# A change to a kernel

A Trainium2 kernel in Tile. Each change is traced through the code before it is run; then its result is given, and at the end why.

## The inputs

From the reference program:

~~~python
D_MODEL = 2048
BATCH = 1
SEQ = 512
DEPTH = 1
CTX_LEN = 256
GRID_W = 64
MIX_WIDTH = D_MODEL
MLSTM_HEAD_DIM = 128
MLSTM_HEADS = (MIX_WIDTH // 2) // MLSTM_HEAD_DIM
MLSTM_WIDTH = MLSTM_HEADS * MLSTM_HEAD_DIM
MLSTM_CHUNK = 128
DIFF_V_DIM = 128
DIFF_QK_DIM = DIFF_V_DIM // 2
DIFF_HEADS = (MIX_WIDTH - MLSTM_WIDTH) // DIFF_V_DIM
DIFF_WIDTH = DIFF_HEADS * DIFF_V_DIM
ROPE_FREQS = DIFF_QK_DIM // 4
ROPE_BASE = 10000.0
Q_BLOCK = 128
D_FF = 5632
CONV_W = 3
N_MOD = 6
EPS = 1e-6
OFF_MQ = 0
OFF_MK = MLSTM_WIDTH
OFF_MV = 2 * MLSTM_WIDTH
OFF_MO = 3 * MLSTM_WIDTH
OFF_MG = 4 * MLSTM_WIDTH
OFF_DQ = OFF_MG + 4 * MLSTM_HEADS
OFF_DK = OFF_DQ + DIFF_HEADS * 2 * DIFF_QK_DIM
OFF_DV = OFF_DK + DIFF_HEADS * 2 * DIFF_QK_DIM
IN_COLS = OFF_DV + DIFF_WIDTH
kernel_name = "hybrid_mlstm_diffattn_convffn_dit_block"
~~~

The reference program's inputs, by name, type and shape:

~~~text
x: float32 [1, 512, 2048]
c: float32 [1, 2048]
ctx: float32 [1, 256, 2048]
c_ctx: float32 [2048]
w_mod: float32 [1, 2048, 12288]
b_mod: float32 [1, 12288]
g_pre_mix: float32 [1, 2048]
g_post_mix: float32 [1, 2048]
w_in: float32 [1, 2048, 7200]
b_gate: float32 [1, 4, 8]
conv_qk_w: float32 [1, 3, 2048]
conv_qk_b: float32 [1, 2048]
g_mlstm: float32 [1, 1024]
lambda_q1: float32 [1, 64]
lambda_k1: float32 [1, 64]
lambda_q2: float32 [1, 64]
lambda_k2: float32 [1, 64]
g_diff: float32 [1, 128]
w_out: float32 [1, 2048, 2048]
g_pre_ffn: float32 [1, 2048]
g_post_ffn: float32 [1, 2048]
w_up: float32 [1, 2048, 11264]
conv_ffn_w: float32 [1, 3, 11264]
conv_ffn_b: float32 [1, 11264]
w_down: float32 [1, 5632, 2048]
~~~

## The kernel

This version passes the check below. Parts that the changes do not touch are left out, as marked.

~~~python
from contextlib import ExitStack
import concourse.bass as bass
import concourse.tile as tile
from concourse import mybir
F32 = mybir.dt.float32
F32R = mybir.dt.float32r
AF = mybir.ActivationFunctionType
ALU = mybir.AluOpType
AX = mybir.AxisListType
PSUM = bass.MemoryType.PSUM
DRAM = bass.MemoryType.DRAM
P = 128
D = 2048
KT = 16
TL = 512
TC = 256
TA = TL + TC
NH = 8
DFF = 5632
NFF = DFF // P
EPS = 1e-6
LAM_INIT = 0.8 - 0.6
QS = 64 ** -0.5
KS = 128 ** -0.5
MQ, MK, MV, MO, DQ, DK, DV = 0, 8, 16, 24, 32, 40, 48
MG = 56
FIRST = [MQ, MQ + 1, MQ + 2, MQ + 3, MO, MO + 1, MO + 2, MO + 3, DQ, DQ + 1, DQ + 2, DQ + 3]
BLOCKS = [1, 1, 2, 3, 3, 3, 3]
MIXG = [[0, 1, 2, 3], [8, 9, 10, 11], [4, 5, 12, 13], [6, 7, 14, 15]]
def _cols(layout):
    off = 0
    out = {}
    for n, w in layout:
        out[n] = (off, off + w)
        off += w
    return out, off
COLS, NCOLS = _cols([
    ("c2", 32), ("bA", 32), ("gpm", 16), ("bB", 64), ("gB", 48),
    ("bg", 1), ("cqk", 64), ("gml", 8), ("gdf", 1), ("lam", 256),
])
TABS, NTABS = _cols([
# ... lines 42 to 45 left out
class Prog:
    def __init__(self, tc, I, out):
        self.tc, self.nc, self.I, self.out = tc, tc.nc, I, out
        self.pin = False
        self.ntick = 0
        self.later = []
        self.queues = ([], [])
    def mm(self, *a, **k):
        return self.pe(self.nc.tensor.matmul(*a, **k))
    def tr(self, out, in_, ident):
        return self.pe(self.nc.tensor.transpose(out, in_, ident))
    def pe(self, ins):
        if self.pin:
            self.tc.keep_in_program_order(ins)
        return ins
    def tick(self):
        if not self.pin:
            return
        self.ntick += 1
        while self.later and self.later[0][0] <= self.ntick:
            self.later.pop(0)[1]()
        q = self.queues[self.ntick % 2]
        if q and next(q[0], True):
            q.pop(0)
    def defer(self, n, fn):
        if self.pin:
            self.later.append((self.ntick + n, fn))
        else:
            fn()
    def slot(self, name, dt=F32):
        return self.p_slot.tile([P, 512], dt, tag="slot", name=name)
    def load_w(self, src, n, act=False):
# ... lines 78 to 80 left out
        for j in range(n // 512):
            if j % 2 == 0:
                w = min(1024, n - j * 512)
                raw = self.p_raw.tile([P, 1024], F32, tag="raw", name="raw")
                self.nc.sync.dma_start(raw[:, :w], src[:, j * 512:j * 512 + w])
            if act:
                hi, lo = bh[:, j, :], bl[:, j, :]
            else:
                hi = self.p_w.tile([P, 512], F32R, tag="whi", name="whi")
                lo = self.p_w.tile([P, 512], F32R, tag="wlo", name="wlo")
            self.split(hi, lo, raw[:, j % 2 * 512:(j % 2 + 1) * 512])
            his.append(hi)
            los.append(lo)
        def get(o, w):
            p, q = o // 512, o % 512
            return his[p][:, q:q + w], los[p][:, q:q + w]
        return get
    def act(self, name):
        return self.p_act.tile([P, 4, 512], F32R, tag="act", name=name)
    def split(self, hi, lo, src):
        self.nc.scalar.copy(hi, src)
        self.nc.vector.tensor_tensor(lo, src, hi.bitcast(F32), ALU.subtract)
    def mm3(self, ps, whi, wlo, ahi, alo, start, stop):
        mm = self.mm
        mm(ps, whi, ahi, start=start, stop=False)
        mm(ps, whi, alo, start=False, stop=False)
        mm(ps, wlo, ahi, start=False, stop=stop)
    def setup(self, ctx):
        nc, tc, I = self.nc, self.tc, self.I
        e = ctx.enter_context
        self.p_c = e(tc.tile_pool(name="const", bufs=1))
        self.p_slot = e(tc.tile_pool(name="slots", bufs=30))
        self.p_act = e(tc.tile_pool(name="acts", bufs=8))
        self.p_raw = e(tc.tile_pool(name="raw", bufs=3))
        self.p_w = e(tc.tile_pool(name="w", bufs=4))
        self.p_s = e(tc.tile_pool(name="small", bufs=2))
        self.ps_mm = e(tc.tile_pool(name="ps_mm", bufs=2, space=PSUM))
        self.ps_cx = e(tc.tile_pool(name="ps_cx", bufs=1, space=PSUM))
        self.ps_big = e(tc.tile_pool(name="ps_big", bufs=1, space=PSUM))
        self.ps_sm = e(tc.tile_pool(name="ps_sm", bufs=3, space=PSUM))
        self.dram = e(tc.tile_pool(name="scr", bufs=1, space=DRAM))
        self.cols = self.p_c.tile([P, NCOLS], F32, name="cols")
        self.tabs = self.p_c.tile([P, NTABS], F32, name="tabs")
        nc.sync.dma_start(self.cols, I["cols"])
        nc.sync.dma_start(self.tabs, I["tabs"])
        self.ident = self.T("ident")
        self.ones = self.T("ones")
        self.mhalf = self.p_c.tile([P, 8], F32, name="mhalf")
        nc.vector.memset(self.mhalf, -0.5)
    def C(self, n):
        a, b = COLS[n]
        return self.cols[:, a:b]
    def T(self, n):
        a, b = TABS[n]
        return self.tabs[:, a:b]
    def rstd(self, dst, ss, n, scale):
        nc = self.nc
        nc.vector.tensor_scalar(dst, ss, scale, EPS, ALU.mult, ALU.add)
        nc.gpsimd.tensor_tensor(dst, dst, self.mhalf[:, :n], ALU.pow)
    def rms_bcast(self, xs, w, name):
        nc = self.nc
        def tmp(n):
            return self.p_st.tile([P, 512], F32, tag=n, name=name + n, bufs=1 if n == "racc" else 2)
        acc = tmp("racc")
        for k in range(KT):
            if k == 0:
                nc.scalar.activation(acc[:, :w], xs[0], AF.Square)
            else:
                sq = tmp("rsq")
                nc.scalar.activation(sq[:, :w], xs[k], AF.Square)
                nc.vector.tensor_tensor(acc[:, :w], acc[:, :w], sq[:, :w], ALU.add)
        n = w // P
        pss = self.ps_sm.tile([P, 512], F32, tag="sm", name=name + "_ss")
        for j in range(n):
            self.mm(pss[:, j:j + 1], acc[:, j * P:(j + 1) * P], self.ones[:, 0:1], start=True, stop=True)
        r = self.p_s.tile([P, 4], F32, tag="r4", name=name + "_r")
        self.rstd(r[:, :n], pss[:, :n], n, 1.0 / D)
        dg = tmp("rsq")
        for j in range(n):
            nc.vector.tensor_scalar(dg[:, j * P:(j + 1) * P], self.ident, r[:, j:j + 1], None, ALU.mult)
        psb = self.ps_sm.tile([P, 512], F32, tag="sm", name=name + "_b")
        self.mm(psb[:, :w], self.ones, dg[:, :w], start=True, stop=True)
        rb = tmp("rrb")
        nc.scalar.copy(rb[:, :w], psb[:, :w])
        return rb
    def mod_a(self, kt):
        nc, I = self.nc, self.I
        ps = self.ps_big.tile([P, 1024], F32, tag="big", name="mod")
        for half in range(4):
            raw = self.p_mr.tile([P, 1024], F32, tag="mraw", name="mraw")
            nc.sync.dma_start(raw, I["wmA"][kt, :, half * 1024:(half + 1) * 1024])
            for j in range(4):
                kc = half * 4 + j
                q = kc % 4
                self.mm(ps[32 * q:32 * q + 32, :256], self.csil[:, kc, :], raw[:, j * 256:(j + 1) * 256],
                                 start=kc < 4, stop=kc >= 12, skip_group_check=True, tile_position=(0, 32 * q))
        res = self.p_st.tile([P, 256], F32, tag="mres", name="mres")
        nc.scalar.copy(res[:, :256], ps[:, :256])
        pc = self.ps_cx.tile([P, 512], F32, tag="cx", name="modc")
        self.mm(pc[:, 0:2], res[:, 0:128], self.T("sel"), start=True, stop=True)
        self.mm(pc[:, 2:4], res[:, 128:256], self.T("sel"), start=True, stop=True)
        a = self.C("bA")
        nc.vector.tensor_scalar(self.modc[:, kt, 0:2], pc[:, 0:2], a[:, 2 * kt:2 * kt + 1], None, ALU.add)
        nc.vector.tensor_scalar(self.modc[:, kt, 2:4], pc[:, 2:4], self.bA1[:, kt:kt + 1],
                                self.C("gpm")[:, kt:kt + 1], ALU.add, ALU.mult)
    def modulate_in(self, kt, which, x, rb, w, hi, lo):
        nc = self.nc
        s = self.modc[:, kt, 2 + which:3 + which]
        sh = self.modc[:, kt, which:which + 1]
        nc.vector.tensor_tensor(x, x, rb[:, :w], ALU.mult)
        nc.scalar.activation(hi, x, AF.Identity, bias=sh, scale=s)
        nc.vector.tensor_scalar(x, x, s, sh, ALU.mult, ALU.add)
        nc.vector.tensor_tensor(lo, x, hi.bitcast(F32), ALU.subtract)
    def modb_steps(self):
        nc, I = self.nc, self.I
        for q in range(4):
            for cc in range(4):
                acc = self.slot("macc")
                for kg in range(4):
                    for j in range(4):
                        if j % 2 == 0:
                            raw = self.p_raw.tile([P, 1024], F32, tag="raw", name="raw")
                            nc.sync.dma_start(raw, I["wmB"][q, cc, kg, :, j * 512:(j + 2) * 512])
                        kc = kg * 4 + j
                        c = self.c1[:, kc:kc + 1]
# ... lines 206 to 208 left out
                        else:
                            nc.vector.scalar_tensor_tensor(acc, r, c, acc, ALU.mult, ALU.add)
                    if kg < 3:
                        yield
                self.defer(12, lambda q=q, cc=cc, acc=acc: self.modb_cols(q, cc, acc))
                yield
    def modb_cols(self, q, cc, acc):
        nc = self.nc
        pc = self.ps_sm.tile([P, 512], F32, tag="sm", name="modr")
        for j in range(4):
            self.mm(pc[:, j:j + 1], acc[:, j * P:(j + 1) * P], self.ones[:, 0:1], start=True, stop=True)
        ks = slice(q * 16 + cc * 4, q * 16 + cc * 4 + 4)
        r = self.mcol[:, ks]
        nc.vector.tensor_tensor(r, pc[:, :4], self.C("bB")[:, ks], ALU.add)
        if q != 1:
            gs = slice((0, 0, 1, 2)[q] * 16 + cc * 4, (0, 0, 1, 2)[q] * 16 + cc * 4 + 4)
            nc.vector.scalar_tensor_tensor(r, r, 1.0 if q == 2 else 0.0, self.C("gB")[:, gs], ALU.add, ALU.mult)
        if q in (0, 3) and cc == 3:
            self.defer(6, lambda: self.modb_row(q))
    def modb_row(self, q):
        pc = self.ps_sm.tile([P, 512], F32, tag="sm", name="modr")
        self.tr(pc[:16, :P], self.mcol[:, q * 16:q * 16 + 16], self.ident)
        t = self.p_s.tile([16, P], F32, tag="mrow", name="mrow", bufs=1)
        self.nc.vector.tensor_copy(t, pc[:16, :P])
        self.nc.gpsimd.dma_start(self.gg_d[q // 3].rearrange("(a b) -> a b", b=P), t)
    def phase_in(self):
        nc, I = self.nc, self.I
        pc = self.p_c
        self.modc = pc.tile([P, KT, 4], F32, name="modc_sb")
        self.bA1 = pc.tile([P, KT], F32, name="bA1")
        self.c1 = pc.tile([P, KT], F32, name="c1")
        self.nlam = pc.tile([P, 1], F32, name="nlam")
        self.gg_d = self.dram.tile([2, D], F32, name="gg_d")
        self.mcol = pc.tile([P, 64], F32, name="mcol")
        lam = self.C("lam").rearrange("p (a b) -> p a b", b=64)
        lt = self.slot("lt")[:, :128].rearrange("p (a b) -> p a b", b=64)
        l2 = self.p_s.tile([P, 2], F32, tag="l2", name="l2")
        nc.vector.tensor_tensor(lt, lam[:, 0::2, :], lam[:, 1::2, :], ALU.mult)
        nc.vector.reduce_sum(l2, lt, axis=AX.X)
        nc.scalar.activation(l2, l2, AF.Exp)
        nc.vector.tensor_tensor(self.nlam, l2[:, 1:2], l2[:, 0:1], ALU.subtract)
        nc.vector.tensor_scalar(self.nlam, self.nlam, -LAM_INIT, None, ALU.add)
        self.steps = self.modb_steps()
        self.nstep = 0
        self.mix = [None] * KT
        self.mix_d = self.dram.tile([KT, P, TL], F32, name="mix_d")
        self.acc_d = self.dram.tile([48, P, TL], F32, name="acc_d")
        self.acc = {}
        with self.tc.tile_pool(name="start", bufs=2) as self.p_st, \
                self.tc.tile_pool(name="mraw", bufs=4) as self.p_mr:
            self.startup()
            self.spill([b + h for h in (1, 2, 3) for b in (MQ, MO, DQ)])
            self.context()
            for base in (MQ, MO, DQ):
                self.lat_tile(base + 4)
            self.spill([b + 4 for b in (MQ, MO, DQ)])
        with self.tc.tile_pool(name="at1", bufs=1) as self.p_at1, \
                self.tc.tile_pool(name="cst", bufs=2) as self.p_cst, \
                self.tc.tile_pool(name="a3", bufs=14) as self.p_a3:
            self.attn_setup()
            self.pin = True
            self.gates_in(*self.proj(MG, True))
            self.queues[0].append(self.gates())
            for h in range(NH):
                if h >= 5:
                    for base in (MQ, MO, DQ):
                        self.lat_tile(base + h)
                elif h >= 1:
                    for base in (MQ, MO, DQ):
                        t = self.slot("accr")
                        nc.sync.dma_start(t, self.acc_d[base + h])
                        self.acc[base + h] = t
                hd = Head()
                if 0 < h < 5:
                    self.step(48)
                self.diff_q(hd, h)
                self.diff_k(hd, h, *self.proj(DK + h, True))
                self.diff_v(hd, h, *self.proj(DV + h, True))
                self.queues[1].append(self.diff_rest(hd, h))
                self.mlstm_qo(hd, h)
                self.mlstm_k(hd, h, *self.proj(MK + h, True))
                self.mlstm_v(hd, h, *self.proj(MV + h, True))
                self.queues[0].append(self.mlstm_rest(hd, h))
            self.phase_out_1()
            while self.queues[0] or self.queues[1] or self.later:
                self.tick()
            self.pin = False
    def step(self, limit):
        if self.nstep < limit:
            self.nstep += 1
            next(self.steps, None)
    def lat_tile(self, m):
        ps, _ = self.proj(m, False)
        self.acc[m] = self.slot("acc")
        self.nc.scalar.copy(self.acc[m], ps)
    def spill(self, ms):
        for m in ms:
            self.nc.gpsimd.dma_start(self.acc_d[m], self.acc.pop(m))
    def startup(self):
        nc, I = self.nc, self.I
        self.csil = self.p_st.tile([P, KT, 32], F32, name="csil", bufs=1)
        c2 = self.C("c2").rearrange("p (k j) -> p k j", j=2)
        th = self.p_st.tile([P, KT, 2], F32, name="cth", bufs=1)
# ... lines 312 to 318 left out
        for k in range(KT):
            t = self.slot("xT")
            nc.sync.dma_start(t, I["xT"][k])
            xs.append(t)
        rb = self.rms_bcast(xs, TL, "rx")
        self.ah = [self.act("lhi") for _ in range(4)]
        self.al = [self.act("llo") for _ in range(4)]
        def prep(kt):
            self.mod_a(kt)
            hi, lo = self.hl(kt)
            self.modulate_in(kt, 0, xs[kt], rb, TL, hi, lo)
        prep(0)
        n = kt0 = woff = 0
        for b, nk in enumerate(BLOCKS):
            if b == 5:
                self.context_stats()
            for part in range(3):
# ... lines 336 to 341 left out
                for j in range(4):
                    m = FIRST[part * 4 + j]
                    n += 1
                    if n % 5 < 2:
                        ps = self.ps_mm.tile([P, 512], F32, tag="mm", name="mm0")
                    else:
                        ps = self.ps_sm.tile([P, 512], F32, tag="sm", name="mm0")
                    for k2 in range(nk):
                        self.mm3(ps, *get((j * nk + k2) * P, P), *self.hl(kt0 + k2), k2 == 0, k2 == nk - 1)
                    if b == 0:
                        self.acc[m] = self.slot("acc")
                        nc.scalar.copy(self.acc[m], ps)
                    else:
                        nc.vector.tensor_tensor(self.acc[m], ps, self.acc[m], ALU.add)
            kt0 += nk
    def context_stats(self):
        nc, I = self.nc, self.I
        self.cxs = []
        for k in range(0, KT, 2):
            t = self.p_st.tile([P, 512], F32, tag="cT", name="cT", bufs=8)
            nc.sync.dma_start(t.rearrange("p (k t) -> p k t", k=2), I["cT"][k // 2])
            self.cxs += [t[:, :TC], t[:, TC:]]
        self.rbc = self.rms_bcast(self.cxs, TC, "rc")
    def context(self):
        self.chl = []
        for kt in range(KT):
            t = self.slot("chl", F32R)
            self.modulate_in(kt, 1, self.cxs[kt], self.rbc, TC, t[:, :TC], t[:, TC:])
            self.chl.append(t)
    def hl(self, kt):
        return self.ah[kt // 4][:, kt % 4, :], self.al[kt // 4][:, kt % 4, :]
    def proj(self, m, with_ctx):
        get = self.load_w(self.I["w1"][m], 2048)
        psl = self.ps_mm.tile([P, 512], F32, tag="mm", name="mm")
        psc = None
        if with_ctx:
            psc = self.ps_cx.tile([P, 512], F32, tag="cx", name="cx")[:, :TC]
# ... lines 379 to 390 left out
    def attn_setup(self):
        nc = self.nc
        pa = self.p_at1
        self.cos = self.slot("cos")
        self.sin = self.slot("sin")
        nc.gpsimd.dma_start(self.cos, self.I["rope"][0])
        nc.gpsimd.dma_start(self.sin, self.I["rope"][1])
        self.cw = pa.tile([P, 16, 4], F32, name="cw")
# ... lines 399 to 401 left out
        self.gml = pa.tile([P, 8], F32, name="gml")
        nc.vector.tensor_scalar(self.gml, self.C("gml"), 0.5, None, ALU.mult)
        self.gdf = pa.tile([P, 1], F32, name="gdf")
        nc.vector.tensor_scalar(self.gdf, self.C("gdf"), 1.0 - LAM_INIT, None, ALU.mult)
    def gates_in(self, psl, psc):
        nc = self.nc
        bg = self.C("bg")
        self.gl, self.gc = self.slot("g_lat"), self.slot("g_ctx")[:, :TC]
        nc.scalar.activation(self.gl, psl, AF.Identity, bias=bg)
        nc.scalar.activation(self.gc, psc, AF.Identity, bias=bg)
    def gates(self):
        nc = self.nc
        R = 40
        pg = self.p_s
        gl, gc = self.gl, self.gc
        if True:
            def g(name):
                return self.p_a3.tile([R, TA], F32, tag="a3", name=name)
# ... lines 420 to 429 left out
            nc.scalar.activation(L_, L_, AF.Ln, bias=1.0)
            nc.vector.scalar_tensor_tensor(F_, F_, 0.0, L_, ALU.min, ALU.subtract)
            nc.vector.memset(L_, 1.0)
            nc.vector.memset(L_[0:8, 0:TA:P], 0.0)
# ... lines 434 to 437 left out
            nc.vector.tensor_tensor_scan(b_[32:40, ::-1], L_[32:40, ::-1], F_[32:40, ::-1], 0.0, ALU.mult, ALU.add)
            nc.vector.tensor_tensor(I_, I_, b_, ALU.subtract)
            nc.vector.memset(L_, 0.0)
            nc.vector.tensor_copy(L_[0:8, P:TA:P], b_[0:8, P - 1:TA - 1:P])
# ... lines 442 to 444 left out
            mp = pg.tile([R, 6], F32, name="g_mp")
            ml = pg.tile([R, 6], F32, name="g_ml")
            dl = pg.tile([R, 6], F32, name="g_dl")
# ... lines 448 to 452 left out
            nc.vector.tensor_copy(ml[32:40, :], M_[32:40, 0:TA:P])
            nc.vector.tensor_tensor(dl, mp, ml, ALU.subtract)
            def v3(t):
                return t.rearrange("r (c t) -> r c t", t=P)
            def bc(t):
                return t.unsqueeze(2).broadcast_to([R, 6, P])
            W_ = F_
            S_ = L_
            nc.vector.tensor_tensor(v3(W_), bc(mp), v3(M_), ALU.subtract)
            nc.scalar.activation(W_, W_, AF.Exp)
            nc.vector.tensor_tensor(v3(S_), v3(I_), bc(ml), ALU.subtract)
            nc.vector.tensor_scalar(S_[0:8, 0:P], S_[0:8, 0:P], dl[0:8, 1:2], None, ALU.add)
            nc.vector.tensor_scalar(S_[32:40, TA - P:TA], S_[32:40, TA - P:TA], dl[32:40, 4:5], None, ALU.add)
# ... lines 466 to 469 left out
            self.row_d = self.dram.tile([2, 2, NH, TL], F32, name="row_d")
            self.dec_d = self.dram.tile([2, NH, 6], F32, name="dec_d")
# ... lines 472 to 476 left out
            self.dec = self.p_at1.tile([P, 2, NH, 6], F32, name="dec")
            nc.gpsimd.dma_start(self.dec.rearrange("p a b c -> p (a b c)"),
                                self.dec_d.rearrange("a b c -> (a b c)").unsqueeze(0).broadcast_to([P, 96]))
            for _ in range(9):
                yield
            pa = self.p_at1
            self.acol = pa.tile([P, 6, 2, 8], F32, name="acol")
            self.wscol = pa.tile([P, 6, 2, 8], F32, name="wscol")
            self.flcol = pa.tile([P, 6, 2, 8], F32, name="flcol")
            for src, dst in ((I_, self.acol), (S_, self.wscol), (b_, self.flcol)):
                ps = self.ps_sm.tile([P, 512], F32, tag="sm", name="gt")
# ... lines 488 to 490 left out
                for d in range(2):
                    nc.scalar.copy(dst[:, :, d, :], pv[:, :, 32 * d:32 * d + 8])
                yield
    def conv3(self, dst, src, w, n):
        nc = self.nc
        nc.scalar.activation(dst, src, AF.Identity, bias=w[:, 3:4], scale=w[:, 1:2])
        nc.vector.scalar_tensor_tensor(dst[:, 1:n], src[:, 0:n - 1], w[:, 0:1], dst[:, 1:n], ALU.mult, ALU.add)
        nc.vector.scalar_tensor_tensor(dst[:, 0:n - 1], src[:, 1:n], w[:, 2:3], dst[:, 0:n - 1], ALU.mult, ALU.add)
    def mlstm_qo(self, hd, h):
        nc = self.nc
        q = self.slot("q")
        self.conv3(q, self.acc.pop(MQ + h), self.cw[:, h, :], TL)
        th = self.slot("qth")
        nc.scalar.activation(th, q, AF.Tanh)
        nc.vector.scalar_tensor_tensor(q, th, 1.0, q, ALU.add, ALU.mult)
        hd.q = q
        to = self.acc.pop(MO + h)
        nc.scalar.activation(to, to, AF.Tanh, scale=0.5)
        nc.vector.tensor_scalar(to, to, 1.0, self.gml[:, h:h + 1], ALU.add, ALU.mult)
        hd.to = to
    def mlstm_k(self, hd, h, psl, psc):
        nc = self.nc
        k = self.p_a3.tile([P, 774], F32, tag="a3", name="k")
        th = self.p_a3.tile([P, 774], F32, tag="a3", name="kth")
        w = self.cw[:, 8 + h, :]
        self.conv3(k[:, 0:TC], psc, w, TC)
        self.conv3(k[:, TC:TA], psl, w, TL)
        nc.scalar.activation(th[:, :TA], k[:, :TA], AF.Tanh, scale=1.0 / KS)
        nc.vector.scalar_tensor_tensor(k[:, :TA], th[:, :TA], 1.0, k[:, :TA], ALU.add, ALU.mult)
        hd.k = k
    def tr6(self, src, name):
        out = []
        for a, n in ((0, 4), (4, 2)):
            ps = self.ps_sm.tile([P, 512], F32, tag="sm", name=name)
            for j in range(n):
                self.tr(ps[:, j * P:(j + 1) * P], src[:, (a + j) * P:(a + j + 1) * P], self.ident)
            out.append((a, n, ps[:, :n * P].rearrange("p (c d) -> p c d", d=P)))
        return out
    def v_in(self, psl, psc):
        vt = self.p_a3.tile([P, 774], F32, tag="a3", name="vt")
        self.nc.scalar.copy(vt[:, 0:TC], psc)
        self.nc.scalar.copy(vt[:, TC:TA], psl)
        return vt
    def v_nat(self, vt, w):
        v = self.p_a3.tile([P, 6, 129], F32, tag="a3", name="v")
        for a, n, pv in self.tr6(vt, "vtp"):
            self.nc.scalar.copy(v[:, a:a + n, 0:P], pv)
        if w > P:
            self.nc.vector.memset(v[:, :, P:P + 1], 1.0)
        return v
    def mlstm_v(self, hd, h, psl, psc):
        hd.v = self.v_in(psl, psc)
    def mlstm_rest(self, hd, h):
# ... lines 544 to 546 left out
        for d in range(2):
            for i, lst in ((0, mrow), (1, wrow)):
                t = self.slot("row")
                nc.sync.dma_start(t, self.row_d[i, d, h:h + 1, :].broadcast_to([P, TL]))
                lst.append(t)
        yield
        yield
        for d in range(2):
            w = mrow[d]
            m = self.T("mf") if d == 0 else self.T("mb")
            for j in range(4):
                col = 2 + j if d == 0 else j
                nc.vector.scalar_tensor_tensor(w[:, j * P:(j + 1) * P], w[:, j * P:(j + 1) * P],
                                               self.acol[:, col, d, h:h + 1], m, ALU.subtract, ALU.max)
            nc.scalar.activation(w, w, AF.Exp, scale=-1.0)
            nc.gpsimd.tensor_tensor(wrow[d], q, wrow[d], ALU.mult)
        parts = self.tr6(k, "kt")
        kw = []
        for d in range(2):
            t = self.p_a3.tile([P, 774], F32, tag="a3", name="kw")
            kw.append(t[:, :TA].rearrange("p (c d) -> p c d", d=P))
        for a0, n, pv in parts:
            for d, a, b, s in ((0, 0, 5, 0), (1, 0, 2, 4), (1, 3, 6, 1)):
                lo, hi = max(a, a0), min(b, a0 + n)
                if lo < hi:
                    nc.vector.tensor_tensor(kw[d][:, lo:hi, :], pv[:, lo - a0:hi - a0, :],
                                            self.wscol[:, s + lo - a:s + hi - a, d, h:h + 1].broadcast_to([P, hi - lo, P]),
                                            ALU.mult)
        yield
        v = self.v_nat(hd.v, 129)
        yield
        pss = self.ps_sm.tile([P, 512], F32, tag="sm", name="s")
        for j in range(4):
            self.mm(pss[:, j * P:(j + 1) * P], k[:, TC + j * P:TC + (j + 1) * P], q[:, j * P:(j + 1) * P],
                    start=True, stop=True)
        for d in range(2):
            nc.vector.tensor_tensor(mrow[d], pss, mrow[d], ALU.mult)
        yield
        C = [self.p_cst.tile([P, 4, 129], F32, tag="cst", name="cst") for _ in range(2)]
        ps = self.ps_sm.tile([P, 512], F32, tag="sm", name="st")
        for d in range(2):
            o = ps[:, d * 129:(d + 1) * 129]
            self.mm(o, kw[d][:, 0, :], v[:, 0, :], start=True, stop=False)
            self.mm(o, kw[d][:, 1, :], v[:, 1, :], start=False, stop=True)
        for d in range(2):
            nc.scalar.copy(C[d][:, 0, :], ps[:, d * 129:(d + 1) * 129])
        yield
        for d in range(2):
            blks = (2, 3, 4) if d == 0 else (5, 4, 3)
            ps = self.ps_sm.tile([P, 512], F32, tag="sm", name="st")
            for i, blk in enumerate(blks):
                self.mm(ps[:, i * 129:(i + 1) * 129], kw[d][:, blk, :], v[:, blk, :], start=True, stop=True)
            for i, blk in enumerate(blks):
                col = blk if d == 0 else blk - 2
                nc.vector.scalar_tensor_tensor(C[d][:, i + 1, :], C[d][:, i, :], self.dec[:, d, h, col:col + 1],
                                               ps[:, i * 129:(i + 1) * 129], ALU.mult, ALU.add)
            yield
        hn = self.slot("hn")
        ss = self.p_s.tile([P, 4], F32, tag="hss", name="hss")
        for j in range(4):
            po = self.ps_sm.tile([P, 512], F32, tag="sm", name="o")
            js = slice(j * P, (j + 1) * P)
            for d in range(2):
                o = po[:, d * 129:(d + 1) * 129]
                st = j if d == 0 else 3 - j
                self.mm(o, mrow[d][:, js], v[:, 2 + j, :], start=True, stop=False)
                self.mm(o, wrow[d][:, js], C[d][:, st, :], start=False, stop=True)
            den = self.p_s.tile([P, 2], F32, tag="den", name="den")
            fl = self.p_s.tile([P, 2], F32, tag="fl", name="fl")
            nc.vector.tensor_copy(fl[:, 0:1], self.flcol[:, 2 + j, 0, h:h + 1])
            nc.vector.tensor_copy(fl[:, 1:2], self.flcol[:, j, 1, h:h + 1])
            pd = po[:, :258].rearrange("p (a b) -> p a b", b=129)[:, :, 128]
            nc.vector.scalar_tensor_tensor(den, pd, -1.0, fl, ALU.mult, ALU.max)
            nc.vector.tensor_tensor(den, pd, den, ALU.max)
            nc.vector.reciprocal(den, den)
            nc.scalar.activation(hn[:, js], po[:, 0:P], AF.Copy, scale=den[:, 0:1])
            nc.vector.scalar_tensor_tensor(hn[:, js], po[:, 129:257], den[:, 1:2], hn[:, js], ALU.mult, ALU.add)
            nc.scalar.activation(self.junk(), hn[:, js], AF.Square, accum_out=ss[:, j:j + 1])
            yield
        self.rstd(ss, ss, 4, 1.0 / P)
        h3 = hn.rearrange("p (a b) -> p a b", b=P)
        nc.vector.tensor_tensor(h3, h3, ss.unsqueeze(2).broadcast_to([P, 4, P]), ALU.mult)
        yield
        yield
        pt = self.ps_sm.tile([P, 512], F32, tag="sm", name="ht")
        for j in range(4):
            self.tr(pt[:, j * P:(j + 1) * P], hn[:, j * P:(j + 1) * P], self.ident)
        nc.vector.tensor_tensor(hd.to, pt, hd.to, ALU.mult)
        self.put_mix(h, hd.to)
        yield
    def rope(self, dst, src):
        nc = self.nc
        t = self.slot("rot")
        nc.vector.stream_shuffle(t, src, [i ^ 16 for i in range(32)])
        nc.vector.tensor_tensor(t, t, self.sin, ALU.mult)
        nc.vector.tensor_tensor(dst, src, self.cos, ALU.mult)
        nc.vector.tensor_tensor(dst, dst, t, ALU.add)
    def diff_q(self, hd, h):
        nc = self.nc
        q = self.acc.pop(DQ + h)
        self.rope(q, q)
        hd.qa = [self.slot("qa", F32R) for _ in range(2)]
        hd.ql = self.slot("ql", F32R)
        for c in range(2):
            cs = slice(64 * c, 64 * c + 64)
            os = slice(64 - 64 * c, 128 - 64 * c)
            nc.scalar.copy(hd.qa[c][cs, :], q[cs, :])
            nc.scalar.copy(hd.qa[c][os, :], q[cs, :])
            nc.vector.tensor_tensor(hd.ql[cs, :], q[cs, :], hd.qa[c][cs, :].bitcast(F32), ALU.subtract)
    def diff_k(self, hd, h, psl, psc):
        nc = self.nc
        k = self.p_a3.tile([P, 774], F32, tag="a3", name="dk")
        nc.scalar.copy(k[:, 0:TC], psc)
        nc.scalar.copy(k[:, TC:TA], psl)
        self.rope(k[:, TC:TA], k[:, TC:TA])
        hd.kb = [self.p_a3.tile([P, 774], F32R, tag="a3", name="kb") for _ in range(2)]
        for c in range(2):
            cs = slice(64 * c, 64 * c + 64)
            os = slice(64 - 64 * c, 128 - 64 * c)
            nc.scalar.copy(hd.kb[c][cs, :TA], k[cs, :TA])
            nc.vector.tensor_tensor(hd.kb[c][os, :TA], k[cs, :TA], hd.kb[c][cs, :TA].bitcast(F32), ALU.subtract)
    def diff_v(self, hd, h, psl, psc):
        hd.dv = self.v_in(psl, psc)
    def diff_rest(self, hd, h):
        nc = self.nc
        on = self.slot("on")
        ss = self.p_s.tile([P, 4], F32, tag="oss", name="oss")
        st = {}
        def score(t, c):
            if c == 0:
                st[t] = ([], self.p_s.tile([P, 2], F32, tag="z", name="z", bufs=3),
                         self.p_s.tile([P, 2], F32, tag="mx", name="mx", bufs=3))
            pr, z, mx = st[t]
            cs = slice(64 * c, 64 * c + 64)
            ts = slice(t * P, (t + 1) * P)
            ps = self.ps_big.tile([P, 1024], F32, tag="big", name="sc")
            for ks in (slice(0, 512), slice(512, TA)):
                self.mm(ps[:, ks], hd.qa[c][:, ts], hd.kb[c][:, ks], start=True, stop=False)
                self.mm(ps[:, ks], hd.ql[cs, ts], hd.kb[c][cs, ks], start=False, stop=True)
            nc.vector.reduce_max(mx[:, c:c + 1], ps[:, :TA], axis=AX.X)
            nc.vector.tensor_scalar(mx[:, c:c + 1], mx[:, c:c + 1], -QS, None, ALU.mult)
            p = self.p_a3.tile([P, 774], F32, tag="a3", name="p")
            nc.scalar.activation(p[:, :TA], ps[:, :TA], AF.Exp, bias=mx[:, c:c + 1], scale=QS, accum_out=z[:, c:c + 1])
            pr.append(p)
            if c == 1:
                rz = self.p_s.tile([P, 2], F32, tag="rz", name="rz", bufs=3)
                cf = self.p_s.tile([P, 1], F32, tag="cf", name="cf")
                nc.vector.reciprocal(rz, z)
                nc.vector.scalar_tensor_tensor(cf, rz[:, 1:2], z[:, 0:1], self.nlam, ALU.mult, ALU.mult)
                nc.vector.scalar_tensor_tensor(pr[0][:, :TA], pr[1][:, :TA], cf, pr[0][:, :TA], ALU.mult, ALU.add)
                st[t] = (pr[0], rz)
        def ptr(t):
            p, rz = st[t]
            pT = self.p_a3.tile([P, 774], F32, tag="a3", name="pT")
            for a, n, pv in self.tr6(p, "pt"):
                nc.scalar.copy(pT[:, a * P:(a + n) * P].rearrange("p (c d) -> p c d", d=P), pv)
            st[t] = (pT, rz)
        def pv(t):
            pT, rz = st.pop(t)
            ts = slice(t * P, (t + 1) * P)
            po = self.ps_sm.tile([P, 512], F32, tag="sm", name="do")
            for j in range(6):
                self.mm(po[:, :P], pT[:, j * P:(j + 1) * P], v[:, j, 0:P], start=j == 0, stop=j == 5)
            nc.scalar.activation(on[:, ts], po[:, :P], AF.Copy, scale=rz[:, 0:1])
            nc.scalar.activation(self.junk(), on[:, ts], AF.Square, accum_out=ss[:, t:t + 1])
        score(0, 0)
        yield
        v = self.v_nat(hd.dv, P)
        yield
        score(0, 1)
        yield
        for t in range(1, 4):
            score(t, 0)
            yield
            ptr(t - 1)
            yield
            score(t, 1)
            yield
            pv(t - 1)
            yield
        ptr(3)
        yield
        pv(3)
        self.rstd(ss, ss, 4, 1.0 / P)
        o3 = on.rearrange("p (a b) -> p a b", b=P)
        nc.vector.tensor_tensor(o3, o3, ss.unsqueeze(2).broadcast_to([P, 4, P]), ALU.mult)
        yield
        yield
        pt = self.ps_sm.tile([P, 512], F32, tag="sm", name="ot")
        for j in range(4):
            self.tr(pt[:, j * P:(j + 1) * P], on[:, j * P:(j + 1) * P], self.ident)
        m = self.slot("mixd")
        nc.scalar.activation(m, pt, AF.Copy, scale=self.gdf)
        self.put_mix(8 + h, m)
        yield
    def put_mix(self, k, t):
        if k % 8 < 6:
            self.nc.gpsimd.dma_start(self.mix_d[k], t)
        else:
            self.mix[k] = t
    def junk(self):
        return self.p_s.tile([P, P], F32, tag="junk", name="junk", bufs=1)
    def get_mix(self, k):
        if self.mix[k] is None:
            self.mix[k] = self.slot("mixr")
            self.nc.sync.dma_start(self.mix[k], self.mix_d[k])
        return self.mix[k]
    def nat_unit(self, get, acts, tt, y, cc, first, pool, tag):
        nc = self.nc
        ts = slice(tt * P, (tt + 1) * P)
        ps = pool.tile([P, 512], F32, tag=tag, name="nat")
        for j in range(4):
            self.mm3b(ps, acts[0][j][:, ts], acts[1][j][:, ts], *get(j * 512, 512), j == 0, j == 3)
            if j % 2 == 1:
                self.tick()
        if first:
            y[tt][cc] = self.slot("y")
            nc.scalar.copy(y[tt][cc], ps)
        else:
            nc.vector.tensor_tensor(y[tt][cc], ps, y[tt][cc], ALU.add)
    def nat_group(self, wsrc, acts, y, first, pool, tag):
        for cc in range(4):
            get = self.load_w(wsrc(cc), 2048)
            for tt in range(4):
                self.nat_unit(get, acts, tt, y, cc, first, pool, tag)
    def nat_last(self, wsrc, acts, y, pool, tag, n_act, each, post):
        gets = [self.load_w(wsrc(cc), 2048, act=cc < n_act) for cc in range(4)]
        for tt in range(4):
            for cc in range(4):
                self.nat_unit(gets[cc], acts, tt, y, cc, False, pool, tag)
                each(tt, cc)
            post(tt)
    def mm3b(self, ps, ahi, alo, whi, wlo, start, stop):
        mm = self.mm
        mm(ps, ahi, whi, start=start, stop=False)
        mm(ps, ahi, wlo, start=False, stop=False)
        mm(ps, alo, whi, start=False, stop=stop)
    def stat(self, ss, cc, t):
        self.nc.scalar.activation(self.junk5(), t, AF.Square, accum_out=ss[:, cc:cc + 1])
    def junk5(self):
        return self.p_x.tile([P, 512], F32, tag="junk5", name="junk5", bufs=2)
    def stat_done(self, ss):
        r = self.p_s.tile([P, 1], F32, tag="rs1", name="rs1")
        self.nc.vector.reduce_sum(r, ss, axis=AX.X)
        self.rstd(r, r, 1, 1.0 / D)
        return r
    def load_row(self, g):
        out = []
        for cc in range(4):
            t = self.p_x.tile([P, 512], F32, tag="row", name="row", bufs=4)
            self.nc.sync.dma_start(t, self.gg_d[g:g + 1, cc * 512:(cc + 1) * 512].broadcast_to([P, 512]))
            out.append(t)
        return out
    def new_ss(self):
        return self.p_s.tile([P, 4], F32, tag="ss4", name="ss4", bufs=4)
    def mix_acts(self, g):
        hi, lo = self.act("mhi"), self.act("mlo")
        for j, k in enumerate(MIXG[g]):
            self.split(hi[:, j, :], lo[:, j, :], self.get_mix(k))
        return [hi[:, j, :] for j in range(4)], [lo[:, j, :] for j in range(4)]
    def phase_out_1(self):
        self.y = [[None] * 4 for _ in range(4)]
        nxt = self.mix_acts(0)
        for g in range(3):
            cur = nxt
            if g < 2:
                nxt = self.mix_acts(g + 1)
            self.nat_group(lambda cc: self.I["wo"][cc, g], cur, self.y, g == 0, self.ps_mm, "mm")
    def phase_out(self):
        nc, I = self.nc, self.I
        y = self.y
        self.x1_d = self.dram.tile([4, P, D], F32, name="x1_d")
# ... lines 819 to 821 left out
        def each(tt, cc):
            self.stat(ssy[tt], cc, y[tt][cc])
            nc.vector.tensor_tensor(y[tt][cc], y[tt][cc], rows[cc], ALU.mult)
        def post(tt):
            r = self.stat_done(ssy[tt])
            ss = self.p_s.tile([P, 4], F32, tag="ssx", name="ssx")
            xs = []
            for cc in range(4):
                xn = self.p_x.tile([P, 512], F32, tag="xn", name="xn", bufs=8)
                cs = slice(cc * 512, (cc + 1) * 512)
                nc.sync.dma_start(xn, I["xn"][tt, :, cs])
                nc.vector.scalar_tensor_tensor(xn, y[tt][cc], r, xn, ALU.mult, ALU.add)
                self.stat(ss, cc, xn)
                nc.gpsimd.dma_start(self.x1_d[tt, :, cs], xn)
                xs.append(xn)
            r2 = self.stat_done(ss)
# ... lines 838 to 842 left out
        rows += self.load_row(0)
        self.nat_last(lambda cc: I["wo"][cc, 3], acts, y, self.ps_mm, "mm", 3, each, post)
        self.ah = [self.act("hhi") for _ in range(4)]
        self.al = [self.act("hlo") for _ in range(4)]
        for tt in range(4):
            if tt == 2:
                self.early = self.up_mm(0, 0, 256)
            ts = slice(tt * P, (tt + 1) * P)
            for cc in range(4):
                if cc:
                    pt = self.ps_sm.tile([P, 512], F32, tag="sm", name="xt")
                else:
                    pt = self.ps_big.tile([P, 1024], F32, tag="big", name="xt")[:, :512]
                for j in range(4):
                    self.tr(pt[:, j * P:(j + 1) * P], y[tt][cc][:, j * P:(j + 1) * P], self.ident)
                hf = self.p_x.tile([P, 512], F32, tag="hf", name="hf", bufs=4)
                for j in range(4):
                    k = cc * 4 + j
                    js = slice(j * P, (j + 1) * P)
                    sh, sc = self.mcol[:, 16 + k:17 + k], self.mcol[:, 32 + k:33 + k]
                    nc.scalar.activation(hf[:, js], pt[:, js], AF.Identity, bias=sh, scale=sc)
                h3 = hf.rearrange("p (a b) -> p a b", b=P)
                hi, lo = self.ah[cc][:, :, ts], self.al[cc][:, :, ts]
                nc.vector.tensor_copy(hi, h3)
                nc.vector.tensor_tensor(lo, h3, hi.bitcast(F32), ALU.subtract)
    def up_mm(self, m, t0, t1, part=None):
        if part is None:
            part = (self.load_w(self.I["wu"][m], 2048), self.ps_mm.tile([P, 512], F32, tag="mm", name="mm"))
        get, ps = part
        for kt in range(KT):
            hi, lo = self.hl(kt)
            self.mm3(ps[:, t0:t1], *get(kt * P, P), hi[:, t0:t1], lo[:, t0:t1], kt == 0, kt == KT - 1)
        return part
    def up(self, m):
        ps = (self.up_mm(m, 256, TL, self.early) if m == 0 else self.up_mm(m, 0, TL))[1]
        u = self.p_x.tile([P, 512], F32, tag="u", name="u", bufs=4)
        c = self.cff.rearrange("p (a b) -> p a b", b=4)
        self.conv3(u, ps, c[:, m, :], TL)
        if m >= 12:
            self.step(64)
        return u
    def phase_ffn(self):
        nc, I = self.nc, self.I
# ... lines 886 to 888 left out
        def each(tt, cc):
            self.stat(ssy[tt], cc, y[tt][cc])
            nc.vector.tensor_tensor(y[tt][cc], y[tt][cc], rows[cc], ALU.mult)
        def post(tt):
            r = self.stat_done(ssy[tt])
            for cc in range(4):
                x1 = self.slot("x1")
                cs = slice(cc * 512, (cc + 1) * 512)
                nc.sync.dma_start(x1, self.x1_d[tt, :, cs])
                nc.vector.scalar_tensor_tensor(x1, y[tt][cc], r, x1, ALU.mult, ALU.add)
                nc.sync.dma_start(self.out[tt, :, cs], x1)
        NG = NFF // 4
        for g in range(NG):
            acts = ([], [])
            for j in range(4):
# ... lines 904 to 907 left out
                nc.vector.tensor_tensor(u, u, v, ALU.mult)
                hi = self.slot("fhi", F32R)
                lo = self.slot("flo", F32R)
                self.split(hi, lo, u)
                acts[0].append(hi)
# ... lines 913 to 918 left out
    def build(self):
        with ExitStack() as ctx:
            self.setup(ctx)
            self.phase_in()
            self.p_x = ctx.enter_context(self.tc.tile_pool(name="ext", bufs=2))
            self.cff = self.p_x.tile([P, 88 * 4], F32, name="cff", bufs=1)
            self.nc.sync.dma_start(self.cff, self.I["cff"])
            self.phase_out()
            self.phase_ffn()
def kernel(**inputs):
# ... lines 929 to 932 left out
    A = {k: np.asarray(v) for k, v in inputs.items()}
    con = np.ascontiguousarray
    def colt(v):
        return v.reshape(-1, P).T
# ... lines 937 to 966 left out
    bm = A["b_mod"][0].reshape(6, D)
    cols = np.zeros((P, NCOLS), f32)
    def put(n, v):
        a, b = COLS[n]
        cols[:, a:b] = v.reshape(P, b - a)
    put("c2", np.stack([colt(A["c"][0]), colt(A["c_ctx"])], axis=2))
    put("bA", np.stack([colt(bm[0]), colt(bm[1])], axis=2))
# ... lines 974 to 985 left out
    arrays["cff"] = con(cf.reshape(4, 2, NFF, P).transpose(3, 2, 1, 0)).reshape(P, 88 * 4)
    lam = np.concatenate([A["lambda_q1"][0], A["lambda_k1"][0], A["lambda_q2"][0], A["lambda_k2"][0]])
    put("lam", np.broadcast_to(lam, (P, 256)))
    arrays["cols"] = cols
    tabs = np.zeros((P, NTABS), f32)
    i = np.arange(P)
# ... lines 992 to 1005 left out
    rope = np.stack([np.tile(np.cos(ang).T, (2, 1)), np.tile((np.sin(ang) * sgn).T, (2, 1))])
    arrays["rope"] = con(rope.astype(f32))
    nc = bacc.Bacc("TRN2", target_bir_lowering=False, num_devices=1)
    I = {}
    arrays = {f"in_{k}": v for k, v in arrays.items()}
    for k, v in arrays.items():
        I[k[3:]] = nc.dram_tensor(k, v.shape, mybir.dt.from_np(v.dtype), kind="ExternalInput").ap()
    out = nc.dram_tensor("out_0_dram", (4, P, D), F32, kind="ExternalOutput").ap()
# ... lines 1014 to 1018 left out
~~~

## The check

Each version is built for the chip and then run in the instruction-level simulator with its race detector on. The run must end, and the outputs must be finite and agree with the reference within bounds. A version can fail by a data race, a semaphore race, a deadlock, NaN or inf, wrong values, a read of memory that it has not written, or a refusal by the build. The simulator fills memory that was never written with NaN and refuses most reads of bytes that still belong to an earlier tile. Tile gives a tile its slot at its first write; tiles of one tag take their slots in the order in which the code first writes them, while other ready work may be reordered; a deadlock over slots is found when the kernel is built. The race detector takes semaphore waits and drains, with what follows from them, as order. Queue order serves between TensorE's matmuls and transposes, except in the row-tile case below; on another engine it does not order a compute instruction's write after an earlier compute instruction's read, whatever the distance. It also counts as data races, when nothing orders them, two engines on one PSUM bank and 32-partition quadrant, reads included; two matmuls from different row tiles of one tiling mode into one bank and quadrant; and two Pool instructions in which different Q7 cores both read or both write the same 16 partitions, the cores being counted from each operand's start partition. A wait on an engine's compute instruction covers its earlier compute instructions. Most reads of SBUF or PSUM bytes last written under another tensor's name are refused, padding included.

## Change 1, to the kernel above

~~~diff
--- before.py
+++ after.py
@@ -646,13 +646,14 @@
         q = self.acc.pop(DQ + h)
         self.rope(q, q)
         hd.qa = [self.slot("qa", F32R) for _ in range(2)]
-        hd.ql = self.slot("ql", F32R)
+        hd.ql = [self.slot("ql", F32R) for _ in range(2)]
         for c in range(2):
             cs = slice(64 * c, 64 * c + 64)
             os = slice(64 - 64 * c, 128 - 64 * c)
             nc.scalar.copy(hd.qa[c][cs, :], q[cs, :])
             nc.scalar.copy(hd.qa[c][os, :], q[cs, :])
-            nc.vector.tensor_tensor(hd.ql[cs, :], q[cs, :], hd.qa[c][cs, :].bitcast(F32), ALU.subtract)
+            for to in (cs, os):
+                nc.vector.tensor_tensor(hd.ql[c][to, :], q[cs, :], hd.qa[c][cs, :].bitcast(F32), ALU.subtract)
     def diff_k(self, hd, h, psl, psc):
         nc = self.nc
         k = self.p_a3.tile([P, 774], F32, tag="a3", name="dk")
@@ -677,12 +678,11 @@
                 st[t] = ([], self.p_s.tile([P, 2], F32, tag="z", name="z", bufs=3),
                          self.p_s.tile([P, 2], F32, tag="mx", name="mx", bufs=3))
             pr, z, mx = st[t]
-            cs = slice(64 * c, 64 * c + 64)
             ts = slice(t * P, (t + 1) * P)
             ps = self.ps_big.tile([P, 1024], F32, tag="big", name="sc")
             for ks in (slice(0, 512), slice(512, TA)):
                 self.mm(ps[:, ks], hd.qa[c][:, ts], hd.kb[c][:, ks], start=True, stop=False)
-                self.mm(ps[:, ks], hd.ql[cs, ts], hd.kb[c][cs, ks], start=False, stop=True)
+                self.mm(ps[:, ks], hd.ql[c][:, ts], hd.kb[c][:, ks], start=False, stop=True)
             nc.vector.reduce_max(mx[:, c:c + 1], ps[:, :TA], axis=AX.X)
             nc.vector.tensor_scalar(mx[:, c:c + 1], mx[:, c:c + 1], -QS, None, ALU.mult)
             p = self.p_a3.tile([P, 774], F32, tag="a3", name="p")
@@ -740,7 +740,7 @@
         self.put_mix(8 + h, m)
         yield
     def put_mix(self, k, t):
-        if k % 8 < 6:
+        if k % 8 < 7:
             self.nc.gpsimd.dma_start(self.mix_d[k], t)
         else:
             self.mix[k] = t
~~~

### Trace

1. Hunks in order.
- `diff_q`: `hd.ql` goes from one "slot" tile to two, F32R [128,512]. Four subtracts per head write both halves, where two wrote one half each.
- `score`: the second matmul goes from 64 rows (`cs`) to 128 rows of `hd.ql[c]` and `hd.kb[c]`. PSUM "big" is unchanged and the local `cs` goes.
- `put_mix`: `k % 8 < 7` sends k=6 and k=14 to `mix_d` as well, leaving only 7 and 15 in slots.

2. Values. For c=0, `qa[0]` holds qhi in rows 0-63 and again in 64-127; `kb[0]` holds khi in 0-63 and klo in 64-127. The first matmul gives qhi·khi + qhi·klo. The new `ql[0]` holds qlo in both halves, so the second gives qlo·khi + qlo·klo. The old one lacked the last, tiny term. c=1 mirrors this. The sum is closer to q·k.

3. Is any row of `ql[c]` unwritten? `for to in (cs, os)` covers 0-63 and 64-127 for each c. Both SBUF inputs start at partition 64c, so they share a start quadrant, and the Trainium skill's hang condition (two SBUF inputs starting in different quadrants) is not met. Output partitions may differ, as `kb[c][os, :TA]` from `k[cs, :TA]` already shows. Inputs are read at F32 and written to F32R tiles.

4. PSUM group. `ks` is 0:512, then 512:768, one bank each. In each, start=True is followed by start=False on the same columns, now with one full row tile. Order between the two is TensorE queue order. Closed.

5. `put_mix`. `MIXG[3]` is [6,7,14,15]. For 6 and 14, `if self.mix[k] is None` leads to a "mixr" slot and a DMA from `mix_d[k]`. `mix_d` has KT=16 rows, and the read follows the write of that DRAM tile, so Tile orders it. The caller in `phase_out` lies in left-out lines; groups 0 to 2 contain neither index.

6. Slots: "slot" has bufs=30, and each head now takes one more. Does the count still close in heads 1 to 4? No slot is saved there by `put_mix`: it spares only k=6 and k=14, which are produced by head 6's generators.
At head h (say 2), `mlstm_rest(1)` was appended after the last projection of head 1. Before `diff_q(2)` there is no projection, only loads and `self.step(48)`, so its row tiles come after `diff_q(2)`.

7. Held when `hn` of head 1 is first written, during head 2's projections:
- `chl`: 16, one per kt, taken to be read by every with-context projection (the lines in `proj` are left out).
- `cos`, `sin`: 2, read up to `diff_k` of head 7.
- `acc[MQ+2]`, `acc[MO+2]`: 2, popped only in `mlstm_qo(2)`.
- `macc`: 1, accumulated over four steps and read by a deferred `modb_cols`.
- `hd.to` of head 1: 1, read after `hn` is transposed.
- `qa` of head 2: 2, and `ql`: 2, read until `score(3, 1)`.
- `mrow`, `wrow`: 4, read by all four `o` matmuls.
Sum: 16+2+2+1+1+4+4 = 30. `hn` is the 31st. With a single `ql` it was the 30th, which fits bufs=30 exactly.

8. Can one of the 30 be released without `hn`? The rows are read through j=3, while `po` lives in "sm" with bufs=3, and each `po` is freed only after `nc.scalar.activation(hn[:, js], po[:, 0:P], ...)`. The fourth `po` therefore waits for `hn`. Matmuls are kept in program order by `keep_in_program_order`, so later scores, projections and `modb_cols` wait behind it. `acc[MQ+2]` needs slot `q`, which is later in the tag's order. `to` needs `hn`.
A release is possible only if a `modb_cols` falls between, or if `hn` comes after `mlstm_qo(2)`. In the latter case `q` and `to` replace the two accumulators and the count stays.

9. How far is this certain? Tick spacing in `proj` and the first lines of `mlstm_rest` are left out, so the position of `hn` against `score(3, 1)` and of `macc` against its reader is not fixed. Four heads repeat the situation, and an escape would have to occur in each.

10. Late heads. In head 7 the old version held k=14, and k=6 once finished; the new one holds neither, so the extra `ql` is paid for. The tail with 16 `y` tiles gains one or two slots. The compensation reaches the late heads only.

11. Weighing. Arithmetic, operands, PSUM and the DRAM round trip close. The exposed point is the 31st slot at `hn` in heads 1 to 4, with its release behind pinned matmuls. The forecast is a slot cycle found at the build; a pass remains possible if the unseen ticks place `macc`'s reader or the last score earlier.

Verdict before the run: it deadlocks (chance of passing: 42 in 100).

### Result

The version deadlocked.

~~~text
DeadlockException: Deadlock detected!
Tile fl_3637 (needed by I-3638, InstTensorCopy from kernel.py::616) is waiting for a slot of tag 'fl' (without tag= or offset=, a tile's tag is its name) of pool 'small' (bufs=2); all of that tag's slots are held by fl_3575, fl_3603.
Tile row_3257 (needed by I-3258, InstDMACopy from kernel.py::550) is waiting for a slot of tag 'slot' of pool 'slots' (bufs=30); all of that tag's slots are held by acc_338, accr_3174, accr_3176, chl_1901, chl_1906, chl_1911, chl_1916, chl_1921, chl_1926, chl_1931, chl_1936, chl_1941, chl_1946, chl_1951, chl_1956, chl_1961, chl_1966, chl_1971, chl_1976, cos_2233, macc_3180, q_2759, qa_3194, qa_3195, ql_3196, ql_3197, row_3251, row_3253, row_3255, sin_2234.
Tile whi_3713 (needed by I-3715, InstTensorCopy from kernel.py::101) is waiting for a slot of tag 'whi' (without tag= or offset=, a tile's tag is its name) of pool 'w' (bufs=4); all of that tag's slots are held by whi_3487, whi_3491, whi_3703, whi_3707.
Tile raw_4114 (needed by I-4115, InstDMACopy from kernel.py::203) is waiting for a slot of tag 'raw' (without tag= or offset=, a tile's tag is its name) of pool 'raw' (bufs=3); all of that tag's slots are held by raw_3711, raw_3921, raw_3931.
If the tiles on a line above must be live at the same time, raise bufs= for their tag or give some of them another tag.
  line 1014, in kernel: with tile.TileContext(nc) as tc:
~~~

## Trying a fix

Step 7 finds the shortage but puts it at `hn`; the message meets it one stage earlier, at the fourth row tile of head 0, `row_3257`. The 30 holders are 16 `chl`, `cos`, `sin`, `macc_3180`, head 0's gate `acc_338` and `q_2759`, three rows, head 1's two `accr`, two `qa` and two `ql`. The second `ql` sets it off. The rows are read by matmuls that `keep_in_program_order` pins ahead of the readers of head 1's tiles. A repair must free one slot while `mlstm_rest` of the previous head runs. `accr_3174` and `accr_3176` are `MQ + 1` and `MO + 1`, unread until `mlstm_qo`, two projections later. Reloading them there spares two slots and keeps both `ql` tiles; a 31st buffer would cost SBUF.

~~~diff
--- before.py
+++ after.py
@@ -275,5 +275,5 @@
                         self.lat_tile(base + h)
                 elif h >= 1:
-                    for base in (MQ, MO, DQ):
+                    for base in (DQ,):
                         t = self.slot("accr")
                         nc.sync.dma_start(t, self.acc_d[base + h])
@@ -286,4 +286,9 @@
                 self.diff_v(hd, h, *self.proj(DV + h, True))
                 self.queues[1].append(self.diff_rest(hd, h))
+                if 0 < h < 5:
+                    for base in (MQ, MO):
+                        t = self.slot("accr")
+                        nc.sync.dma_start(t, self.acc_d[base + h])
+                        self.acc[base + h] = t
                 self.mlstm_qo(hd, h)
                 self.mlstm_k(hd, h, *self.proj(MK + h, True))
~~~

With four rows the count becomes 16+2+1+2+4+4 = 29, and `hn` takes the place of `q`, so one slot stays spare. The reloads follow the projection of `DV + h`; the message's numbers put `hn` before that, and its rows are likely released by then. The risk is a rest generator that runs past `mlstm_qo`, or a second `macc` beside `q`, `qth` and `on`. Both seem less likely than a pass. Chance of passing: 80 in 100.

The patched version passed the check.

The run confirms that the pool closes in all heads with both `ql` tiles kept; it was not run on a chip. The patch cures the fault for the check by shortening two live ranges, with the accumulators of `MQ` and `MO` loaded later in the code. That `hn` precedes those loads is likely only, as tick spacing rests on left-out lines. The sentence on pinned matmuls before the run holds for the readers of head 1's `qa` and `ql`, but not for its accumulators. `conv3` reads `accr_3174` and writes the new `q`, whose slot comes after the fourth row's in the tag's order. `accr_3176` stays in use as `hd.to`.

## Why change 1 failed

The rule comes from the check's text and the message: tag "slot" has `bufs=30`, its tiles take slots at their first writes in code order, and a cycle over them is found at the build. Before the change a head held one `ql`, so the fourth row took the 30th slot and fitted exactly. Nothing else protected these lines: there was no spare slot at that point.

On a chip. The build stops while the instructions are being ordered, so no program exists and nothing reaches a chip.

The trace in hindsight. The forecast was right. Step 6 found the extra slot, and steps 7 and 8 the full pool and the release behind pinned matmuls. Step 7's "`hn` is the 31st" and step 11's "the 31st slot at `hn`" do not name the first stall, which comes at the fourth row, before `hn` is reached. The message settles two doubts: all 16 `chl` are held, which rested on the left-out `proj`, and `macc` is held at the stall, which step 9 left open. The stall came in head 1, within the "heads 1 to 4" forecast.

To carry over. When a change adds a tile to a shared tag whose pool is nearly full, count the live tiles at each first write of that tag in code order, including tiles still read by unfinished generators, and take the earliest write past `bufs`, not a later one. Such a write only waits if a held tile can still be released without it; it is a deadlock when the last use of every held tile depends on it.
